# A change to a kernel

A Trainium2 kernel in Tile. Each change is traced through the code before it is run; then its result is given, and at the end why.

## The inputs

From the reference program:

~~~python
D_MODEL = 2048
BATCH = 1
SEQ = 256
DEPTH = 1
CTX_LEN = 256
GRID_W = 64
MIX_WIDTH = D_MODEL
MLSTM_HEAD_DIM = 128
MLSTM_HEADS = (MIX_WIDTH // 2) // MLSTM_HEAD_DIM
MLSTM_WIDTH = MLSTM_HEADS * MLSTM_HEAD_DIM
MLSTM_CHUNK = 128
DIFF_V_DIM = 128
DIFF_QK_DIM = DIFF_V_DIM // 2
DIFF_HEADS = (MIX_WIDTH - MLSTM_WIDTH) // DIFF_V_DIM
DIFF_WIDTH = DIFF_HEADS * DIFF_V_DIM
ROPE_FREQS = DIFF_QK_DIM // 4
ROPE_BASE = 10000.0
Q_BLOCK = 128
D_FF = 5632
CONV_W = 3
N_MOD = 6
EPS = 1e-6
OFF_MQ = 0
OFF_MK = MLSTM_WIDTH
OFF_MV = 2 * MLSTM_WIDTH
OFF_MO = 3 * MLSTM_WIDTH
OFF_MG = 4 * MLSTM_WIDTH
OFF_DQ = OFF_MG + 4 * MLSTM_HEADS
OFF_DK = OFF_DQ + DIFF_HEADS * 2 * DIFF_QK_DIM
OFF_DV = OFF_DK + DIFF_HEADS * 2 * DIFF_QK_DIM
IN_COLS = OFF_DV + DIFF_WIDTH
DEPTH_2 = 2
ROPE_THETA = 10000.0
GQA_HEADS = 8
GQA_KV_HEADS = 2
GQA_GROUP = GQA_HEADS // GQA_KV_HEADS
GQA_HEAD_DIM = 128
GQA_WIDTH = GQA_HEADS * GQA_HEAD_DIM
MLA_HEADS = 8
MLA_NOPE_DIM = 128
MLA_ROPE_DIM = 64
def setup_inputs(seed=0):
    out = dict(first_inputs(seed))
    for name, value in second_inputs(seed + 1).items():
        if name != "x":
            out[name + "_2"] = value
    return out
def setup_inputs(seed=0):
    import zlib
    import numpy as np
    out = dict(_drawn_inputs(seed))
    spreads = {}
    factors = {'g_pre_mix': 4.003,
     'g_post_mix': 3.4,
     'conv_qk_b': 8.0,
     'g_mlstm': 6.493,
     'lambda_q1': 8.0,
     'lambda_k1': 2.952,
     'lambda_q2': 2.944,
     'g_diff': 4.935,
     'g_pre_ffn': 2.818,
     'g_post_ffn': 3.78,
     'conv_ffn_b': 7.447,
     'ctx_2': 4.299,
     'b_ada_2': 8.0,
     'norm_g_2': 8.0,
     'q_gain_2': 8.0,
     'k_gain_2': 8.0,
     'cq_gain_2': 8.0,
     'ckv_gain_2': 8.0,
     'w_uq_2': 3.735,
     'final_g_2': 2.911}
    for name, (base, spread) in spreads.items():
        noise = np.random.default_rng([zlib.crc32(name.encode()), seed]).standard_normal(out[name].shape)
        drawn = base * np.exp(spread * noise) if base else spread * noise
        out[name] = __import__('jax').numpy.asarray(drawn.astype(out[name].dtype))
    for name, factor in factors.items():
        out[name] = (out[name] * factor).astype(out[name].dtype)
    return out
~~~

## The kernel

This version passes the check below. Parts that the changes do not touch are left out, as marked.

~~~python
from collections import deque
import numpy as np
import concourse.bass as bass
from concourse import mybir
F32 = mybir.dt.float32
F32R = mybir.dt.float32r
AF = mybir.ActivationFunctionType
ALU = mybir.AluOpType
AX = mybir.AxisListType
EPS = 1e-6
D = 2048
KT = 16
# ... lines 13 to 58 left out
    def ap(self, *dims):
        a = self.arena.tile[:, self.o:self.o + self.n]
        if len(dims) == 2:
            a = a.rearrange("p (a b) -> p a b", b=dims[1])
        elif len(dims) == 3:
            a = a.rearrange("p (a b c) -> p a b c", b=dims[1], c=dims[2])
        return a
    def free(self):
        self.arena.give(self)
# ... lines 68 to 70 left out
class HL:
# ... lines 72 to 74 left out
    def H(self, k, n):
        return self.v[0][:, k:k + n, :]
    def L(self, k, n):
        return self.v[1][:, k:k + n, :]
    def get(self, k, t0, n):
        return self.v[0][:, k, t0:t0 + n], self.v[1][:, k, t0:t0 + n]
    def free(self):
        for b in self.b:
            b.free()
class Prog:
# ... lines 85 to 93 stand in the diff
        owner = {}
# ... lines 95 to 111 left out
        hl = {}
        st = {"dma": 0, "split": 0}
# ... lines 114 to 116 left out
                tile = self.wf.tile([128, 2048], F32, name="wf")
# ... lines 118 to 137 left out
        for i, s in enumerate(self.steps):
            if s[0] in "ug":
# ... lines 140 to 146 left out
                    s[4](h, lo)
# ... lines 148 to 177 stand in the diff
    def cc(self, name, *dims):
# ... lines 179 to 192 left out
    def mm(self, out, lhsT, rhs, start=True, stop=True):
        self.nc.tensor.matmul(out, lhsT=lhsT, rhs=rhs, start=start, stop=stop)
# ... lines 195 to 197 left out
    def ps(self, tag, *dims):
        t = (self.pside3 if tag == "s3" else self.pside).tile([128, 512], F32, name=tag)
        if len(dims) == 2:
            return t[:, :dims[0] * dims[1]].rearrange("p (a b) -> p a b", b=dims[1])
        if len(dims) == 3:
            return t[:, :dims[0] * dims[1] * dims[2]].rearrange("p (a b c) -> p a b c", b=dims[1], c=dims[2])
        return t
    def split2(self, h_out, l_out, src):
        self.nc.scalar.copy(out=h_out, in_=src)
        self.nc.vector.tensor_tensor(out=l_out, in0=src, in1=h_out, op=ALU.subtract)
    def tok_slab(self, mat, u0, pairs, hT, tbs, evict, ncols=512):
        acc = {}
        n = len(pairs)
        for i, pr in enumerate(pairs):
            def fn(H, L, i=i, pr=pr):
                h3 = H.rearrange("p (a b) -> p a b", b=ncols)
                l3 = L.rearrange("p (a b) -> p a b", b=ncols)
                for tb in tbs:
                    if i == 0:
                        acc[tb] = self.pmm.tile([128, 512], F32, name="mm")
                    o = acc[tb][:, :ncols]
                    for j in range(2):
                        xh, xl = hT(2 * pr + j, tb * 128, 128)
                        self.mm(o, xh, h3[:, j], i == 0 and j == 0, False)
                        self.mm(o, xh, l3[:, j], False, False)
# ... lines 223 to 229 stand in the diff
        n = len(kts)
        nb = (nft + per - 1) // per
        for i, ks in enumerate(kts):
            def fn(H, L, i=i, ks=ks):
                h3 = H[:, :len(ks) * nft * 128].rearrange("p (a b) -> p a b", b=nft * 128)
                l3 = L[:, :len(ks) * nft * 128].rearrange("p (a b) -> p a b", b=nft * 128)
                for b in range(nb):
                    if i == 0:
                        acc[b] = self.pmm.tile([128, 512], F32, name="mm")
                    for f in range(b * per, min(nft, b * per + per)):
                        o = acc[b][:, (f % per) * T:(f % per) * T + T]
                        for j, k in enumerate(ks):
                            xh, xl = hT(k, t0, T)
                            wh, wl = h3[:, j, f * 128:f * 128 + 128], l3[:, j, f * 128:f * 128 + 128]
                            self.mm(o, wh, xh, i == 0 and j == 0 and f == b * per, False)
                            self.mm(o, wh, xl, False, False)
# ... lines 246 to 270 stand in the diff
    def gemv_feat(self, s, use):
        f = self.pgv.tile([128, 512], F32, name="gv")[:, :8].rearrange("p (a b) -> p a b", b=2)
        for j in range(4):
            self.mm(f[:, j, :], s[:, j * 128:(j + 1) * 128], self.cc("sel"))
        use(f)
    def mod_pair(self, mat, group, pair, cs, bias, gname, dst, token=None):
        def done(s):
# ... lines 278 to 284 left out
            if token:
                self.tokens.add(token)
        return self.gemv(mat, group, cs, bias, done)
    def mod_row(self, mat, group, slab, cs, bias, dst, post=None, token=None):
        def done(s):
            f = self.pgv.tile([128, 512], F32, name="gv")
            self.mm(f[0:2, :], self.cc("sel"), s)
            r = self.gsb.tile([128, 512], F32, name="gsb")
            if post is None:
                self.nc.scalar.copy(out=r[0:2, :], in_=f[0:2, :])
            else:
                p = self.gsb.tile([128, 512], F32, name="gsb")
# ... lines 297 to 313 left out
    def record(self, fn):
        keep, self.steps = self.steps, []
        fn()
        got, self.steps = self.steps, keep
        return got
    def build(self):
        tc, nc, a = self.tc, self.nc, self.a
        self.pools = []
        def P(name, bufs=1, side="left", **k):
# ... lines 323 to 329 left out
        const = P("const")
        self.wf = P("wf", self.wf_bufs)
# ... lines 332 to 334 left out
        self.biasp = P("bias", 1)
        self.gsb = P("gsb", 2)
        self.pgv = P("pgv", 1, space=PSUM)
        self.pmm = P("pmm", 4, side="right", space=PSUM)
        self.pside = P("pside", 1, space=PSUM)
# ... lines 340 to 346 stand in the diff
        self.cs = const.tile([128, 16, 32], F32, name="cs")
        self.sq = const.tile([128, 2, 4], F32, name="sq")
        self.sqc = const.tile([128, 2, 4], F32, name="sqc")
        self.rsc = const.tile([128, 2], F32, name="rsc")
        self.cwh = const.tile([128, 48], F32, name="cwh")
        self.cbh = const.tile([128, 16], F32, name="cbh")
# ... lines 353 to 359 stand in the diff
        nc.vector.tensor_scalar(out=self.cwh, in0=self.cc("cqw"), scalar1=0.5, scalar2=None, op0=ALU.mult)
# ... lines 361 to 380 left out
    def first_mixer(self):
# ... lines 382 to 385 left out
        dq = pd.tile([128, 2, 1024], F32, name="dq")
        dk = pd.tile([128, 4, 1024], F32, name="dk")
# ... lines 388 to 438 left out
        def group(pair):
            st = self.mod_pair("wmod", pair, pair, self.cs, bmod, "g_pre_mix", self.mod)
# ... lines 441 to 447 stand in the diff
            if ci == 0:
                nc.scalar.copy(out=dst, in_=src)
# ... lines 450 to 459 left out
        def heads():
            g = self.cvt.tile([128, 1024], F32, name="gm", bufs=1)
            nc.gpsimd.dma_start(out=g, in_=a["g_mlstm"].to_broadcast([128, 1024]))
            def out_gate():
                nc.vector.tensor_scalar(out=g, in0=g, scalar1=0.5, scalar2=None, op0=ALU.mult)
                for tb in range(2):
# ... lines 466 to 471 stand in the diff
                self.push(after_heads)
            self.push(out_gate)
# ... lines 474 to 476 left out
        for ci, prs in enumerate(CHUNKS):
# ... lines 478 to 481 left out
            def gate_slab():
                nonlocal unit
                self.feat_slab("win", unit, [[k for ks in kts for k in ks]], 1, hT, 512,
                               lambda b, p, ci=ci, last=ci == len(CHUNKS) - 1: (acc(ci, gp, p), gates_ready() if last else None))
                unit += 1
# ... lines 487 to 490 left out
                    def ev(b, p, s=s, ci=ci):
                        f = s * 4 + b * per
                        acc(ci, dst[:, f:f + per, :].rearrange("p a b -> p (a b)"), p)
                        if after:
                            for g in range(f, f + per):
                                after(g)
# ... lines 497 to 501 left out
                    def ev(tb, p, s=s, ci=ci):
                        if heads:
                            acc(ci, dst[:, tb, 4 * s:4 * s + 4, 0:128], p.rearrange("p (a b) -> p a b", b=128))
                        else:
                            acc(ci, dst[:, tb - tbs[0], s * 512:s * 512 + 512], p)
# ... lines 507 to 523 left out
            else:
                self.v(start_mlstm)
# ... lines 526 to 532 stand in the diff
        def oT(kt, t0, n):
            H, L = ot["m" if kt < 8 else "d"]
# ... lines 535 to 539 left out
        def split_heads(src, key, tb, g):
            p = self.ps("s2", 4, 128)
            for k in range(4):
                self.tr(p[:, k, :], src[:, tb, (4 * g + k) * 128:(4 * g + k) * 128 + 128])
            H, L = ot[key]
            self.split2(H[:, 4 * g:4 * g + 4, tb * 128:tb * 128 + 128], L[:, 4 * g:4 * g + 4, tb * 128:tb * 128 + 128], p)
        def after_d_part():
            def fn():
                self.release(self.cvt, hp)
                xpool = P("X")
                self.X = xpool.tile([128, 2, D], F32, name="X")
# ... lines 551 to 556 left out
                for g in range(2):
                    for tb in range(2):
                        split_heads(mo, "m", tb, g)
            return fn
# ... lines 561 to 567 stand in the diff
                    self.release(scr["pool"], pd)
                    fa = P("F", side="right").tile([128, F_SIZE], F32, name="F")
                    self.F = Arena(fa, F_SIZE, F32)
                    self.gg = self.F.alloc(D)
# ... lines 572 to 579 stand in the diff
        def y_evict(half):
            def ev(tb, p, s):
                o = self.X[:, tb, s * 512:s * 512 + 512]
                if half == 0:
                    nc.scalar.copy(out=o, in_=p)
                else:
                    nc.vector.tensor_tensor(out=o, in0=o, in1=p, op=ALU.add)
                    self.sumsq(o, self.sq[:, tb, s:s + 1])
            return ev
        for half in range(2):
            def slabs():
                for s in range(4):
                    self.tok_slab("wout", half * 16 + s * 4, [4 * half + p for p in range(4)], oT, [0, 1],
                                  lambda tb, p, s=s, half=half: y_evict(half)(tb, p, s))
# ... lines 594 to 603 stand in the diff
            self.load_row(self.gg.ap(), "ga1", 0)
# ... lines 605 to 618 left out
    def sumsq(self, src, out):
        j = self.gsb.tile([128, 512], F32, name="gsb")
        self.nc.scalar.activation(out=j[:, :src.shape[1]], in_=src, func=AF.Square, accum_out=out)
# ... lines 622 to 626 left out
    def load_row(self, out, key, v):
        self.nc.gpsimd.dma_start(out=out, in_=self.gate_rows[key][v:v + 1, :].to_broadcast([128, D]))
    def push_diff(self, dq, dk, dv, scr, after):
# ... lines 630 to 632 left out
        T = lambda name, *s, bufs=2: pool.tile([128] + list(s), F32, name=name, bufs=bufs)
# ... lines 634 to 659 left out
        def turn(x, g, tag):
            p = self.ps(tag, 4, 128)
            for k in range(4):
# ... lines 663 to 675 stand in the diff
            for c in range(2):
                self.mm(s[c].rearrange("p (a b) -> p a b", b=128), dq[64 * c:64 * c + 64, t, h * 128:h * 128 + 128],
# ... lines 678 to 693 left out
            q = self.ps("s2", 4, 128)
# ... lines 695 to 711 left out
        def item(i):
            if i < 16:
                scores(*jobs[i])
            if 1 <= i < 17:
                turn_p(*jobs[i - 1])
# ... lines 717 to 723 stand in the diff
            w = self.cwh[:, 3 * (ft0 + g):3 * (ft0 + g) + 3]
# ... lines 725 to 729 left out
            for o, i, k in ((slice(1, 256), slice(0, 255), 0), (slice(0, 255), slice(1, 256), 2)):
                nc.vector.scalar_tensor_tensor(out=t3[:, :, o], in0=p3[:, :, i], scalar=w[:, k:k + 1], in1=t3[:, :, o],
# ... lines 732 to 738 stand in the diff
        I, F, B, W = t(512), t(512), t(512), t(512)
        G = keep.tile([64, 512], F32, name="mG")
        TM = keep.tile([128, 10, 64], F32, name="mTM")
# ... lines 742 to 745 left out
        bias = self.cc("b_gate")
        rows = (slice(0, 32), slice(32, 64))
        order = ((0, 1, 2, 3), (1, 0, 3, 2))
# ... lines 749 to 796 left out
        def turn():
            p = self.ps("s0", 8, 64)
            p2 = self.ps("s1", 8, 64)
# ... lines 800 to 805 left out
            self.mm(p2.rearrange("p a b -> p (a b)")[:, 256:512], one, DX)
# ... lines 807 to 814 stand in the diff
        return self.n_uid
    def mlstm_heads(self, mq, mk, mv, mo, G, TM, DB, pool):
        nc = self.nc
        T = lambda name, *s, bufs=1: pool.tile([128] + list(s), F32, name=name, bufs=bufs)
        ks = 128.0 ** -0.5
# ... lines 820 to 822 left out
            kt = self.ps("s0", 4, 128)
            for c in range(4):
                self.tr(kt[:, c, :], mk[:, h, c * 128:c * 128 + 128])
            s = self.ps("s1", 2, 128)
            for c in range(2):
                self.mm(s[:, c, :], mk[:, h, 256 + c * 128:384 + c * 128], mq[:, h, c * 128:c * 128 + 128])
            gb = self.ps("s2", 2, 256)
# ... lines 830 to 850 left out
            u = [self.ps("s0"), self.ps("s1")]
# ... lines 852 to 866 left out
            b0, b1, b2 = self.ps("s2"), self.ps("s0"), self.ps("s1")
# ... lines 868 to 896 left out
        def norms(h):
            hh, r = sh.pop(("n", h))
# ... lines 899 to 914 stand in the diff
        nc = self.nc
        def pair_fn(p):
# ... lines 917 to 927 left out
            if p == 7:
# ... lines 929 to 936 stand in the diff
        nc, a = self.nc, self.a
        st = {}
# ... lines 939 to 990 left out
        def all_pieces():
            f0 = 0
            u0 = 0
            for pc, n in enumerate(PIECES):
# ... lines 995 to 1009 left out
                for s in range(4):
                    def ev(tb, p, s=s, pc=pc, last=last):
# ... lines 1012 to 1016 left out
                        if last:
                            self.sumsq(o, self.sq[:, tb, s:s + 1])
# ... lines 1019 to 1025 stand in the diff
        def update():
# ... lines 1027 to 1039 left out
    def push_load_build(self, src, rs, mods, v, dst, token):
        nc = self.nc
        st = {}
        def load(p):
            b = self.F.alloc(512)
            nc.gpsimd.dma_start(out=b.ap(2, 256), in_=src[:, :, 256 * p:256 * p + 256].rearrange("t p c -> p t c"))
            st[p] = b
        def pair_fn(p):
# ... lines 1048 to 1063 left out
            st[p].free()
# ... lines 1065 to 1072 stand in the diff
        self.kv = {}
# ... lines 1074 to 1079 left out
        def lat_start(l):
            rs = [self.rstd(self.sq[:, t, 0:1], 1, D) for t in range(2)]
            m["h"] = self.hl(16, 256)
# ... lines 1083 to 1106 stand in the diff
            for t in range(2):
                r = self.rstd4(self.sq[:, t, :], D)
                x = self.X[:, t, :]
# ... lines 1110 to 1116 stand in the diff
        pairs = list(range(8))
# ... lines 1118 to 1120 left out
        kv = self.kv.setdefault((l, who), {})
        F = self.F_alloc
# ... lines 1123 to 1142 left out
        def heads_turn(x, n, dst, tag):
            p = self.ps(tag, n, 128)
            for h in range(n):
# ... lines 1146 to 1151 stand in the diff
                nc.scalar.copy(out=kv["v"].ap(2, 256)[:, t], in_=p[:, 256:512])
# ... lines 1153 to 1168 stand in the diff
                if i == 0 and b == 0:
                    s[name] = F(2048)
                o = s[name].ap(8, 256)[:, 4 * i + 2 * b:4 * i + 2 * b + 2, :].rearrange("p a b -> p (a b)")
                nc.scalar.activation(out=o, in_=p, func=AF.Tanh, scale=0.5)
                nc.vector.scalar_tensor_tensor(out=o, in0=o, scalar=1.0, in1=p, op0=ALU.add, op1=ALU.mult)
            self.feat_slab(w, u0, kts, 4, hT, 256, ev)
        def c_slab(u0, name, gname):
# ... lines 1176 to 1184 left out
            def item(t, b):
# ... lines 1186 to 1193 left out
                b.free()
# ... lines 1195 to 1202 stand in the diff
            p = self.ps(tag)[:, 0:256]
# ... lines 1204 to 1209 left out
        def kr_slab():
            def ev(b, p):
# ... lines 1212 to 1218 stand in the diff
        def attn_gqa():
            self.push(lambda: s.__setitem__("oa", self.hl(8, 256)))
# ... lines 1221 to 1227 stand in the diff
                if l == 0 and not lat:
# ... lines 1229 to 1234 left out
        cq = lambda kt, t0, n: s["cq"].get(kt, t0, n)
        ckv = lambda kt, t0, n: s["ckv"].get(kt, t0, n)
        ck = [[0, 1], [2, 3]]
        def uq_rope():
            def ev(b, p):
                if b == 0:
                    s["qr"] = F(1024)
                o = s["qr"].ap(4, 256)[:, 2 * b:2 * b + 2, :]
# ... lines 1243 to 1249 stand in the diff
                s["qn", 2 * i + b] = F(512)
                nc.scalar.copy(out=s["qn", 2 * i + b].ap(), in_=p)
            self.feat_slab("wuq_%d" % l, 2 + 2 * i, ck, 4, cq, 256, ev)
        def uk(i):
            def ev(b, p):
                kv["kn", 2 * i + b] = F(512)
                nc.scalar.copy(out=kv["kn", 2 * i + b].ap(), in_=p)
            self.feat_slab("wukv_%d" % l, 2 * i, ck, 4, ckv, 256, ev)
        def uv(i):
            def ev(t, p):
                for b in range(2):
                    if t == 0:
                        kv["vm", 2 * i + b] = F(512)
# ... lines 1263 to 1271 stand in the diff
                return [(s["qn", h // 2].ap(2, 256)[:, h % 2, t * 128:t * 128 + 128], lambda K: K["kn", h // 2].ap(2, 256)[:, h % 2, :]),
                        (s["qr"].ap(4, 256)[r, h // 2, t * 128:t * 128 + 128], lambda K: K["r"].ap()[r])]
            v = lambda h: [K["vm", h // 2].ap(2, 2, 128)[:, h % 2, t, :] for K in keys for t in range(2)]
            def end(h):
# ... lines 1276 to 1296 stand in the diff
            kr_slab()
# ... lines 1298 to 1300 left out
            for i in range(2):
                uk(i)
# ... lines 1303 to 1337 stand in the diff
        sh = {}
# ... lines 1339 to 1356 left out
        def turn(h):
            pt = sh["t"].ap(nk // 128, 256)
            for t in range(2):
                x = self.ps("s%d" % (2 + t), nk // 128, 128)
                for k in range(nk // 128):
                    self.tr(x[:, k, :], sh["p"][t].ap()[:, k * 128:k * 128 + 128])
                nc.scalar.copy(out=pt[:, :, t * 128:t * 128 + 128], in_=x)
        def values(h):
# ... lines 1365 to 1367 left out
            for k, vv in enumerate(vs):
                self.mm(x, vv, pt[:, k, :], k == 0, k == len(vs) - 1)
# ... lines 1370 to 1434 stand in the diff
    for i, (kts, cols) in enumerate(units):
# ... lines 1436 to 1486 left out
def lay_out(i):
    i = {k: np.asarray(v) for k, v in i.items()}
    o = {}
    c512 = lambda s: range(s, s + 512)
    pairs = [[2 * p, 2 * p + 1] for p in range(8)]
# ... lines 1492 to 1511 left out
        units.append(([k for p in prs for k in pairs[p]], list(gcol)))
# ... lines 1513 to 1532 left out
    for l in range(2):
# ... lines 1534 to 1544 left out
        o["wuq_%d" % l] = pack_units(w, [(p, list(col[512 * s:512 * s + 512])) for s in (2, 0, 1) for p in pairs[:2]])
# ... lines 1546 to 1552 stand in the diff
    put("c", fm(i["c"][0]))
# ... lines 1554 to 1598 left out
~~~

## The check

Each version is built for the chip and then run in the instruction-level simulator with its race detector on. The run must end, and the outputs must be finite and agree with the reference within bounds. A version can fail by a data race, a semaphore race, a deadlock, NaN or inf, wrong values, a read of memory that it has not written, or a refusal by the build. The simulator fills memory that was never written with NaN and refuses most reads of bytes that still belong to an earlier tile. Tile gives a tile its slot at its first write; tiles of one tag take their slots in the order in which the code first writes them, while other ready work may be reordered; a deadlock over slots is found when the kernel is built.

## Change 1, to the kernel above

~~~diff
--- before.py
+++ after.py
@@ -85,9 +85,9 @@
     def __init__(self, tc, aps, dbg=None):
         self.tc, self.nc, self.a, self.dbg = tc, tc.nc, aps, dbg or {}
         self.steps = []
-        self.q = deque()
-        self.rate = 1.0
-        self.credit = 0.0
+        self.qs = {}
+        self.ready = {}
+        self.clock = 0.0
         self.tokens = set()
     def run(self):
         tiles = []
@@ -148,30 +148,55 @@
                 else:
                     s[3](raw[owner[i]])
                     used(owner[i])
-                self.credit += self.rate
-                while self.credit >= 1.0:
-                    self.credit -= 1.0
-                    if self.q:
-                        self.q.popleft()()
+                self.clock += s[5] if s[0] == "u" else 1.0
+                self.pump()
             elif s[0] == "v":
                 s[1]()
             elif s[0] == "need":
                 while s[1] not in self.tokens:
-                    self.q.popleft()()
-        while self.q:
-            self.q.popleft()()
+                    q = next((q for q in self.qs if any(x[0] == s[1] for x in self.qs[q])), None)
+                    q = q or next(q for q in ["a"] + list(self.qs) if self.qs.get(q))
+                    self.pop(q)
+                    self.pump()
+        for q in list(self.qs):
+            self.flush(q)
+    def push(self, fn, delay=0.0, pe=0.0, q="a"):
+        d = self.qs.setdefault(q, deque())
+        if not d:
+            self.ready[q] = self.clock + delay
+        d.append((fn, delay, pe))
+    def push_token(self, t, q="a"):
+        self.push(t, 0.0, 0.0, q)
+    def push_wait(self, t, q="a"):
+        self.push(("wait", t), 0.0, 0.0, q)
+    def blocked(self, q):
+        f = self.qs[q][0][0]
+        return isinstance(f, tuple) and f[1] not in self.tokens
+    def pop(self, q):
+        d = self.qs[q]
+        fn, _, pe = d.popleft()
+        if isinstance(fn, str):
+            self.tokens.add(fn)
+        elif isinstance(fn, tuple):
+            assert fn[1] in self.tokens
+        else:
+            fn()
+        self.clock += pe
+        if d:
+            self.ready[q] = self.clock + d[0][1]
+    def pump(self):
+        n = 0
+        for q in list(self.qs):
+            while self.qs[q] and self.ready[q] <= self.clock and n < 3 and not self.blocked(q):
+                n += 0 if isinstance(self.qs[q][0][0], (str, tuple)) else 1
+                self.pop(q)
+    def flush(self, q):
+        while self.qs.get(q):
+            self.pop(q)
     def v(self, fn):
         self.steps.append(("v", fn))
     def need(self, token):
         self.steps.append(("need", token))
-    def set_rate(self, r):
-        def fn():
-            self.rate = r
-        self.v(fn)
-    def push(self, fn):
-        self.q.append(fn)
-    def push_token(self, t):
-        self.q.append(lambda: self.tokens.add(t))
     def dump(self, name, ap):
         if name in self.dbg:
             self.nc.gpsimd.dma_start(out=self.dbg[name], in_=ap)
@@ -223,7 +248,7 @@
                         self.mm(o, xl, h3[:, j], False, i == n - 1 and j == 1)
                     if i == n - 1:
                         evict(tb, acc.pop(tb))
-            self.steps.append(("u", mat, u0 + i, 1024, fn))
+            self.steps.append(("u", mat, u0 + i, 1024, fn, len(tbs) * 6 * ncols / 2400))
     def feat_slab(self, mat, u0, kts, nft, hT, T, evict, t0=0):
         per = 512 // T
         acc = {}
@@ -246,25 +271,24 @@
                             self.mm(o, wl, xh, False, i == n - 1 and j == len(ks) - 1 and f == min(nft, b * per + per) - 1)
                     if i == n - 1:
                         evict(b, acc.pop(b))
-            self.steps.append(("u", mat, u0 + i, len(ks) * nft * 128, fn))
+            self.steps.append(("u", mat, u0 + i, len(ks) * nft * 128, fn, nft * len(ks) * 3 * T / 2400))
     def gemv(self, mat, group, cs, bias, done):
         st = {}
         out = []
         def tile_fn(raw, i):
             if i == 0:
-                st["b"] = self.biasp.tile([1, 512], F32, name="bias")
-                self.nc.gpsimd.dma_start(out=st["b"], in_=bias[group:group + 1, :])
+                st["b"] = self.biasp.tile([2, 512], F32, name="bias")
+                self.nc.gpsimd.dma_start(out=st["b"], in_=bias[group:group + 1, :].to_broadcast([2, 512]))
                 st["a"] = self.pgv.tile([128, 512], F32, name="gv")
             a = st["a"]
             for j in range(4):
                 self.mm(a[32 * j:32 * j + 32, :], cs[:, 4 * i + j, :], raw[:, j * 512:(j + 1) * 512],
-                        i == 0, i == 3 and j > 0)
+                        i == 0, i == 3)
             if i == 3:
-                self.mm(a[0:32, :], self.one32[:, :], st["b"], False, True)
                 s = self.gsb.tile([128, 512], F32, name="gsb")
                 self.nc.scalar.copy(out=s, in_=a)
-                st["s"] = s
-                self.q.appendleft(lambda: done(s))
+                self.nc.gpsimd.tensor_tensor(out=s[0:2], in0=s[0:2], in1=st["b"], op=ALU.add)
+                self.push(lambda: done(s), 4.0, 0.3, "gv")
         for i in range(4):
             out.append(("g", mat, group * 4 + i, lambda raw, i=i: tile_fn(raw, i)))
         return out
@@ -340,7 +364,6 @@
         self.dram = P("dram", 1, space=bass.MemoryType.DRAM)
         self.tables = []
         self.mhalf = const.tile([128, 8], F32, name="mhalf")
-        self.one32 = const.tile([1, 32], F32, name="one32")
         self.ssq = const.tile([128, 4], F32, name="ssq")
         self.mod = const.tile([128, 16, 2, 2], F32, name="mod")
         self.modf = const.tile([128, 16, 2, 2], F32, name="modf")
@@ -353,7 +376,6 @@
         self.gate_rows = {k: self.dram.tile([2, D], F32, name="row_" + k) for k in ("ga1", "ga2", "l0", "l1")}
         self.xc_dram = self.dram.tile([2, 128, D], F32, name="xc_dram")
         nc.vector.memset(self.mhalf, -0.5)
-        nc.vector.memset(self.one32, 1.0)
         self.load_table(const, "cv1", CV1)
         self.load_table(const, "cc1", CC1)
         self.set_cs("c", "c_ctx")
@@ -441,7 +463,8 @@
             last = st[-1]
             def fn(raw):
                 last[3](raw)
-                self.q.insert(1, lambda: (build(pair), self.tokens.add("hT%d" % pair)))
+                self.push(lambda: build(pair), 1.0, 0.9, "gv")
+                self.push_token("hT%d" % pair, "gv")
             st[-1] = last[:3] + (fn,)
             return st
         def acc(ci, dst, src):
@@ -466,6 +489,7 @@
                     nc.scalar.activation(out=mo[:, tb], in_=mo[:, tb], func=AF.Tanh, scale=0.5)
                     nc.vector.scalar_tensor_tensor(out=mo[:, tb], in0=mo[:, tb], scalar=1.0, in1=g, op0=ALU.add, op1=ALU.mult)
             def go():
+                self.flush("g")
                 self.release(mg["gates"])
                 mg["heads"] = P("mheads", 2, side="right")
                 self.mlstm_heads(mq, mk, mv, mo, *mg["g"], mg["heads"])
@@ -526,7 +550,6 @@
                 self.steps += self.record(m_part)
                 self.v(lambda: heads())
                 side = [s for g in range(6) for s in self.mod_pair("wmod", 12 + g, g, self.cs, bmod, "g_pre_ffn", self.modf)]
-                self.set_rate(1.0)
                 self.steps += self.spread(self.record(d_part), side)
         ot = {}
         scr = {}
@@ -561,7 +584,7 @@
         def after_diff(h, tb):
             if h % 4 == 3 and tb == 1:
                 for t in range(2):
-                    self.push(lambda t=t: split_heads(dq, "d", t, h // 4))
+                    self.push(lambda t=t: split_heads(dq, "d", t, h // 4), 3.0, 0.5, "d")
             if h == 7 and tb == 1:
                 def fn():
                     self.dump("do", dq)
@@ -572,8 +595,8 @@
                     self.xld = [self.F.alloc(D) for _ in range(2)]
                     for t in range(2):
                         nc.gpsimd.dma_start(out=self.xld[t].ap(), in_=a["x"][t])
-                self.push(fn)
-                self.push_token("doT")
+                self.push(fn, 0, 0, "d")
+                self.push_token("doT", "d")
         self.need("mlstm_done")
         self.v(after_d_part())
         self.ysq = {}
@@ -594,10 +617,8 @@
             if half == 0:
                 side = [s for g in range(6, 8) for s in self.mod_pair("wmod", 12 + g, g, self.cs, bmod, "g_pre_ffn", self.modf)]
                 side += [s for g in range(4) for s in self.mod_row("wmod", 8 + g, g, self.cs, bmod, self.gate_rows["ga1"], a["g_post_mix"])]
-                self.set_rate(0.6)
                 self.steps += self.spread(self.record(slabs), side)
                 self.need("doT")
-                self.set_rate(1.0)
             else:
                 self.steps += self.record(slabs)
         def update():
@@ -663,13 +684,16 @@
                 self.tr(p[:, k, :], x[:, (4 * g + k) * 128:(4 * g + k) * 128 + 128])
             nc.scalar.copy(out=x[:, 512 * g:512 * g + 512], in_=p.rearrange("p a b -> p (a b)"))
         self.push(lams)
-        for g in range(2):
-            self.push(lambda g=g: (turn(dk[:, 0], g, "s0"), turn(dk[:, 1], g, "s1")))
-        for t in range(2):
-            self.push(lambda t=t: rope(dk[:, 2 + t], t))
-            self.push(lambda t=t: rope(dq[:, t], t))
-            self.push(lambda t=t: (turn(dk[:, 2 + t], 0, "s0"), turn(dk[:, 2 + t], 1, "s1")))
-            self.push(lambda t=t: (turn(dq[:, t], 0, "s0"), turn(dq[:, t], 1, "s1")))
+        self.push(lambda: rope(dk[:, 2], 0))
+        self.push(lambda: (turn(dk[:, 0], 0, "s0"), turn(dk[:, 1], 0, "s1")), 0, 0.9)
+        self.push(lambda: rope(dq[:, 0], 0))
+        self.push(lambda: (turn(dk[:, 0], 1, "s0"), turn(dk[:, 1], 1, "s1")), 2, 0.9)
+        self.push(lambda: rope(dk[:, 3], 1))
+        self.push(lambda: (turn(dk[:, 2], 0, "s0"), turn(dk[:, 2], 1, "s1")), 2, 0.9)
+        self.push(lambda: rope(dq[:, 1], 1))
+        self.push(lambda: (turn(dq[:, 0], 0, "s0"), turn(dq[:, 0], 1, "s1")), 2, 0.9)
+        self.push(lambda: (turn(dk[:, 3], 0, "s0"), turn(dk[:, 3], 1, "s1")), 2, 0.9)
+        self.push(lambda: (turn(dq[:, 1], 0, "s0"), turn(dq[:, 1], 1, "s1")), 2, 0.9)
         sh = {}
         def scores(h, t):
             s = [self.ps("s0"), self.ps("s1")]
@@ -717,7 +741,7 @@
             if i >= 2:
                 values(*jobs[i - 2])
         for i in range(18):
-            self.push(lambda i=i: item(i))
+            self.push(lambda i=i: item(i), 2.5, 2.6)
     def conv_push(self, dst, T, ft0):
         nc = self.nc
         def item(g):
@@ -732,7 +756,7 @@
                                                op0=ALU.mult, op1=ALU.add)
             nc.scalar.activation(out=p, in_=t, func=AF.Tanh)
             nc.vector.scalar_tensor_tensor(out=p, in0=p, scalar=1.0, in1=t, op0=ALU.add, op1=ALU.mult)
-        return lambda g: self.push(lambda: item(g))
+        return lambda g: self.push(lambda: item(g), 0.5)
     def mlstm_gates(self, gp, pool, keep):
         nc = self.nc
         t = lambda n: pool.tile([64, n], F32, name="mg%d" % self.uid())
@@ -807,8 +831,8 @@
             nc.scalar.copy(out=TM[:, 0:8, :], in_=p)
             nc.vector.tensor_copy(TM[:, 8:10, :], p2[:, 0:2, :])
             nc.vector.tensor_copy(DB, p2[:, 4:8, :])
-        for f in (one_pass, sums, maxima, weights, turn):
-            self.push(f)
+        for f, d in ((one_pass, 0), (sums, 1), (maxima, 1), (weights, 2), (turn, 6)):
+            self.push(f, d, 0.2, "g")
         return G, TM, DB
     def uid(self):
         self.n_uid = getattr(self, "n_uid", 0) + 1
@@ -899,16 +923,11 @@
             for c in range(2):
                 o = mo[:, c, h * 128:h * 128 + 128]
                 nc.vector.scalar_tensor_tensor(out=o, in0=hh[:, c], scalar=r[:, c:c + 1], in1=o, op0=ALU.mult, op1=ALU.mult)
-        def both(*fs):
-            self.push(lambda: [f() for f in fs])
         for h in range(8):
-            self.push(lambda h=h: scores(h))
-            self.push(lambda h=h: states(h))
-            if h:
-                both(lambda h=h: outs(h), lambda h=h: norms(h - 1))
-            else:
-                self.push(lambda h=h: outs(h))
-        self.push(lambda: norms(7))
+            self.push(lambda h=h: scores(h), 2.5, 1.7)
+            self.push(lambda h=h: states(h), 4.5, 1.3)
+            self.push(lambda h=h: (outs(h), norms(h - 1) if h else None), 3.0, 1.8)
+        self.push(lambda: norms(7), 3.0)
     def hl(self, n, T):
         return HL(self, n, T)
     def push_build(self, src, rs, mods, v, dst, bufs, token, now=False):
@@ -929,8 +948,8 @@
                 for b in bufs[0] + bufs[1]:
                     b.free()
         for p in range(8):
-            self.push(lambda p=p: pair_fn(p))
-        self.push_token(token)
+            self.push(lambda p=p: pair_fn(p), 1.5, 0.5, "b")
+        self.push_token(token, "b")
     def scratch(self, n, k=2):
         return [self.F.alloc(n) for _ in range(k)]
     def ffn(self):
@@ -1019,7 +1038,6 @@
                     self.tok_slab("wdn", u0, list(range(n // 2)), st_a, [0, 1], ev)
                     u0 += n // 2
                 f0 += n
-        self.set_rate(1.0)
         body = self.record(all_pieces)
         cut = max(i for i, s in enumerate(body) if s[0] == "u" and s[1] == "wup")
         self.steps += self.spread(body[:cut], side) + body[cut:]
@@ -1065,8 +1083,8 @@
             if p == 7:
                 st["h"].free()
         for p in range(8):
-            self.push(lambda p=p: pair_fn(p))
-        self.push_token(token)
+            self.push(lambda p=p: pair_fn(p), 3.0, 0.5, "b")
+        self.push_token(token, "b")
     def second(self):
         nc, a = self.nc, self.a
         m = {}
@@ -1083,24 +1101,19 @@
             self.push_build(lambda t, p: self.X[:, t, 256 * p:256 * p + 256], [r[:, 0:1] for r in rs], (self.mod, self.modf)[l], 0,
                             m["h"], (self.scratch(512), self.scratch(512)), "h%d" % l)
         self.need("hc0")
-        ctx = self.record(lambda: self.mixer(0, "ctx", m, "hc"))
+        ctx = self.record(lambda: self.mixer(0, "ctx", m, "hc", half=lambda: lat_start(0)))
         self.steps += self.spread(ctx, side)
-        self.steps += self.record(lambda: self.mix_out(0, "ctx"))
-        self.v(lambda: lat_start(0))
         self.need("h0")
-        self.mixer(0, "lat", m, "h")
         def ctx1():
             r = self.rstd4c
             m["hc"] = self.hl(16, 256)
             self.push_load_build(self.xc_dram, [r[t][:, 0:1] for t in range(2)], self.modf, 1, m["hc"], "hc1")
-        self.v(ctx1)
-        self.mix_out(0, "lat")
+        self.mixer(0, "lat", m, "h", half=ctx1)
         self.need("hc1")
         self.v(lambda: lat_start(1))
         self.mixer(1, "ctx", m, "hc", full=False)
         self.need("h1")
         self.mixer(1, "lat", m, "h")
-        self.mix_out(1, "lat")
         def last():
             fg = self.F.alloc(D)
             nc.gpsimd.dma_start(out=fg.ap(), in_=a["final_g"].to_broadcast([128, D]))
@@ -1110,7 +1123,7 @@
                 nc.vector.scalar_tensor_tensor(out=x, in0=x, scalar=r[:, 0:1], in1=fg.ap(), op0=ALU.mult, op1=ALU.mult)
                 nc.sync.dma_start(out=self.out[t], in_=x)
         self.v(last)
-    def mixer(self, l, who, m, key, full=True):
+    def mixer(self, l, who, m, key, full=True, half=None):
         nc = self.nc
         lat = who == "lat"
         hT = lambda kt, t0, n: m[key].get(kt, t0, n)
@@ -1146,6 +1159,7 @@
                 self.tr(p[:, h, :], x[:, h])
             nc.scalar.copy(out=dst, in_=p)
         def kv_slab():
+            bs = []
             def ev(t, p):
                 if t == 0:
                     kv["k"], kv["v"] = F(512), F(512)
@@ -1153,16 +1167,25 @@
                 b = F(256)
                 nc.scalar.copy(out=b.ap(), in_=p[:, 0:256])
                 self.push(lambda: heads_norm(b.ap(2, 128), 2, gains(1), t))
-                self.push(lambda: (heads_turn(b.ap(2, 128), 2, kv["k"].ap(2, 256)[:, :, t * 128:t * 128 + 128], "s0"), b.free()))
+                bs.append(b)
+                if t == 1:
+                    for u in range(2):
+                        self.push(lambda u=u: (heads_turn(bs[u].ap(2, 128), 2, kv["k"].ap(2, 256)[:, :, u * 128:u * 128 + 128], "s0"),
+                                               bs[u].free()), 3.0, 0.3)
             self.tok_slab(w, 0, pairs, hT, [0, 1], ev)
         def q_slab(i):
+            bs = []
             def ev(t, p):
                 if t == 0 and i == 0:
                     s["q"] = F(2048)
                 b = F(512)
                 nc.scalar.copy(out=b.ap(), in_=p)
                 self.push(lambda: heads_norm(b.ap(4, 128), 4, gains(0), t))
-                self.push(lambda: (heads_turn(b.ap(4, 128), 4, s["q"].ap(8, 256)[:, 4 * i:4 * i + 4, t * 128:t * 128 + 128], "s1"), b.free()))
+                bs.append(b)
+                if t == 1:
+                    for u in range(2):
+                        self.push(lambda u=u: (heads_turn(bs[u].ap(4, 128), 4, s["q"].ap(8, 256)[:, 4 * i:4 * i + 4, u * 128:u * 128 + 128], "s1"),
+                                               bs[u].free()), 4.0, 0.5)
             self.tok_slab(w, 8 + 8 * i, pairs, hT, [0, 1], ev)
         def gate_slab(u0, name, i):
             def ev(b, p):
@@ -1195,8 +1218,8 @@
             def push():
                 s[name] = self.hl(4, 256)
                 for t, b in later:
-                    self.push(lambda t=t, b=b: item(t, b))
-                self.push_token("%s%d%s" % (name, l, who))
+                    self.push(lambda t=t, b=b: item(t, b), 2.5, 0.5, "c")
+                self.push_token("%s%d%s" % (name, l, who), "c")
             self.tok_slab(w, u0, pairs, hT, [0, 1], ev)
             return push
         def rotate(x, raw, tag):
@@ -1212,7 +1235,7 @@
                 kv["r"] = F(256)
                 nc.scalar.copy(out=kv["r"].ap(), in_=p[:, 0:256])
                 if lat:
-                    self.push(lambda: rotate(kv["r"].ap(), kv["r"].ap(), "s2"))
+                    self.push(lambda: rotate(kv["r"].ap(), kv["r"].ap(), "s2"), 1.0, 0.4, "c")
             self.feat_slab(w, 56, [list(range(8)), list(range(8, 16))], 1, hT, 256, ev)
         def free_h():
             m[key].free()
@@ -1221,7 +1244,8 @@
             keys = [self.kv[l, "ctx"], kv] if lat else [kv]
             q = lambda h, t: [(s["q"].ap(8, 256)[:, h, t * 128:t * 128 + 128], lambda K, h=h: K["k"].ap(2, 256)[:, h // 4, :])]
             v = lambda h: [K["v"].ap(2, 256)[:, t, (h // 4) * 128:(h // 4) * 128 + 128] for K in keys for t in range(2)]
-            self.push_attention(8, q, keys, v, 128.0 ** -0.5, lambda h: s["ga"].ap(8, 256)[:, h, :], lambda: s["oa"], 0, lambda h: None)
+            self.push_attention(q, keys, v, 128.0 ** -0.5, lambda h: s["ga"].ap(8, 256)[:, h, :], lambda: s["oa"], lambda h: None,
+                                4.3)
             def end():
                 s["q"].free()
                 s["ga"].free()
@@ -1243,7 +1267,7 @@
                 nc.scalar.copy(out=o.rearrange("p a b -> p (a b)"), in_=p)
                 if lat:
                     for k in range(2):
-                        self.push(lambda k=k: rotate(o[:, k], o[:, k], "s%d" % (2 + k)))
+                        self.push(lambda k=k: rotate(o[:, k], o[:, k], "s%d" % (2 + k)), 1.0, 0.4, "c")
             self.feat_slab("wuq_%d" % l, 0, ck, 4, cq, 256, ev)
         def uq_nope(i):
             def ev(b, p):
@@ -1263,9 +1287,9 @@
                     nc.scalar.copy(out=kv["vm", 2 * i + b].ap(2, 2, 128)[:, :, t, :],
                                    in_=p[:, 256 * b:256 * b + 256].rearrange("p (a b) -> p a b", b=128))
             self.tok_slab("wukv_%d" % l, 4 + 2 * i, [0, 1], ckv, [0, 1], ev)
-        def attn_mla(i):
-            if i == 0:
-                self.push(lambda: s.__setitem__("ob", self.hl(8, 256)))
+        def attn_mla():
+            self.push(lambda: self.flush("c"))
+            self.push(lambda: s.__setitem__("ob", self.hl(8, 256)))
             keys = [self.kv[l, "ctx"], kv] if lat else [kv]
             def q(h, t):
                 r = slice(64 * (h % 2), 64 * (h % 2) + 64)
@@ -1276,21 +1300,23 @@
                 if h % 2 == 0:
                     return
                 s["qn", h // 2].free()
+                if h == 1:
+                    self.tokens.add("pair0%d%s" % (l, who))
                 if l == 0 and not lat:
                     return
                 for K in keys:
                     K["kn", h // 2].free()
                     K["vm", h // 2].free()
-            self.push_attention(4, lambda h, t: q(h + 4 * i, t), keys, lambda h: v(h + 4 * i), 192.0 ** -0.5,
-                                lambda h: s["gb"].ap(8, 256)[:, h + 4 * i, :], lambda: s["ob"], 4 * i, lambda h: end(h + 4 * i))
-            if i == 1:
-                def fin():
-                    s["gb"].free()
-                    s["qr"].free()
-                    if not (l == 0 and not lat):
-                        for K in keys:
-                            K["r"].free()
-                self.push(fin)
+            self.push_attention(q, keys, v, 192.0 ** -0.5, lambda h: s["gb"].ap(8, 256)[:, h, :], lambda: s["ob"], end,
+                                6.0, "uv%d%s" % (l, who))
+            def fin():
+                s["gb"].free()
+                s["qr"].free()
+                if not (l == 0 and not lat):
+                    for K in keys:
+                        K["r"].free()
+            self.push(fin)
+            self.push_token("mla%d%s" % (l, who))
         self.o = s
         if not full:
             kv_slab()
@@ -1303,35 +1329,36 @@
                 uv(i)
             self.v(lambda: s["ckv"].free())
             return
-        self.set_rate(1.0)
         kv_slab()
         q_slab(0)
         q_slab(1)
         gate_slab(24, "ga", 0)
+        self.v(attn_gqa)
         gate_slab(32, "ga", 1)
-        self.v(attn_gqa)
         self.v(c_slab(40, "ckv", "ckvg%d" % l))
         self.v(c_slab(48, "cq", "cqg%d" % l))
         kr_slab()
+        gate_slab(58, "gb", 0)
         self.need("gqa%d%s" % (l, who))
-        self.set_rate(1.0)
-        gate_slab(58, "gb", 0)
         gate_slab(66, "gb", 1)
         self.v(free_h)
         self.need("cq%d%s" % (l, who))
         uq_rope()
-        for i in range(2):
-            uq_nope(i)
-            uk(i)
-            uv(i)
-            self.v(lambda i=i: attn_mla(i))
-            self.set_rate(2.0)
-        self.v(lambda: (s["cq"].free(), s["ckv"].free()))
-        self.v(lambda: self.push_token("mla%d%s" % (l, who)))
-        self.set_rate(1.0)
+        uq_nope(0)
+        uk(0)
+        uv(0)
+        self.v(attn_mla)
+        out = self.mix_out(l, who, half)
+        out[0]()
+        uq_nope(1)
+        self.need("pair0%d%s" % (l, who))
+        uk(1)
+        uv(1)
+        self.v(lambda: (self.tokens.add("uv%d%s" % (l, who)), s["cq"].free(), s["ckv"].free()))
+        out[1]()
     def F_alloc(self, n):
         return self.F.alloc(n)
-    def push_attention(self, nh, q, keys, v, scale, gate, o, o0, end):
+    def push_attention(self, q, keys, v, scale, gate, o, end, pe, wait=None):
         nc = self.nc
         F = self.F_alloc
         nk = len(keys) * 256
@@ -1370,65 +1397,82 @@
             ob = sh["o"].ap()
             nc.vector.scalar_tensor_tensor(out=ob, in0=x, scalar=0.5, in1=gate(h), op0=ALU.mult, op1=ALU.mult)
             O = o()
-            self.split2(O.H(o0 + h, 1)[:, 0], O.L(o0 + h, 1)[:, 0], ob)
+            self.split2(O.H(h, 1)[:, 0], O.L(h, 1)[:, 0], ob)
             end(h)
         def item(i):
             if i >= 2:
                 values(i - 2)
-            if 1 <= i < nh + 1:
+            if 1 <= i < 9:
                 turn(i - 1)
-            if i < nh:
+            if i < 8:
                 scores(i)
-            if i == nh + 1:
+            if i == 9:
                 for b in sh["p"] + [sh["t"], sh["o"]]:
                     b.free()
-        for i in range(nh + 2):
-            self.push(lambda i=i: item(i))
-    def mix_out(self, l, who):
+        for i in range(10):
+            if i == 4 and wait:
+                self.push_wait(wait)
+            self.push(lambda i=i: item(i), 4.0 if nk == 512 else 3.5, nk / 512 * pe)
+    def mix_out(self, l, who, half=None):
         nc, a = self.nc, self.a
         lat = who == "lat"
-        self.need("mla%d%s" % (l, who))
         s = self.o
         st = {}
         def oT(kt, t0, n):
             return (s["oa"] if kt < 8 else s["ob"]).get(kt % 8, t0, n)
-        def start():
-            st["g"] = self.F.alloc(D)
-            self.load_row(st["g"].ap(), "l%d" % l, 0 if lat else 1)
+        def load(part, sl):
+            c = slice(sl * 512, sl * 512 + 512)
+            g = self.F.alloc(512)
+            nc.gpsimd.dma_start(out=g.ap(), in_=self.gate_rows["l%d" % l][(0 if lat else 1):(1 if lat else 2), c].to_broadcast([128, 512]))
+            x = None
             if not lat:
-                st["x"] = self.F.alloc(2 * D)
-                for t in range(2):
-                    nc.gpsimd.dma_start(out=st["x"].ap(2, D)[:, t], in_=a["ctx2"][t])
-        self.v(start)
-        for sl in range(4):
-            def ev(t, p, sl=sl):
+                x = self.F.alloc(1024)
+                src = self.xc_dram if part else a["ctx2"]
+                nc.gpsimd.dma_start(out=x.ap(2, 512), in_=src[:, :, c].rearrange("t p c -> p t c"))
+            st[part, sl] = (g, x)
+        order = [(k, i) for k in range(2) for i in range(4)]
+        def slab(i):
+            part, sl = order[i]
+            if i == 0:
+                self.v(lambda: load(0, 0))
+            if i == 4:
+                self.need("mla%d%s" % (l, who))
+                if half:
+                    self.v(half)
+            def ev(t, p):
                 c = slice(sl * 512, sl * 512 + 512)
-                x = (self.X if lat else st["x"].ap(2, D))[:, t, c]
-                b = self.F.alloc(512)
-                nc.vector.tensor_tensor(out=b.ap(), in0=p, in1=st["g"].ap()[:, c], op=ALU.mult)
-                nc.vector.tensor_tensor(out=x, in0=x, in1=b.ap(), op=ALU.add)
-                b.free()
-                self.sumsq(x, (self.sq if lat else self.sqc)[:, t, sl:sl + 1])
-            self.tok_slab("wout2_%d" % l, 8 * sl, list(range(8)), oT, [0, 1], ev)
+                g, xb = st[part, sl]
+                x = self.X[:, t, c] if lat else xb.ap(2, 512)[:, t]
+                b = self.gsb.tile([128, 512], F32, name="gsb")
+                nc.vector.tensor_tensor(out=b, in0=p, in1=g.ap(), op=ALU.mult)
+                nc.vector.tensor_tensor(out=x, in0=x, in1=b, op=ALU.add)
+                if part == 1:
+                    self.sumsq(x, (self.sq if lat else self.sqc)[:, t, sl:sl + 1])
+                if not lat:
+                    nc.gpsimd.dma_start(out=self.xc_dram[t, :, c], in_=x)
+                if t == 1:
+                    g.free()
+                    if xb:
+                        xb.free()
+            if i < 7:
+                self.v(lambda n=order[i + 1]: load(*n))
+            self.tok_slab("wout2_%d" % l, 16 * part + 4 * sl, [4 * part + k for k in range(4)], oT, [0, 1], ev)
         def end():
-            for b in (st["g"], s["oa"], s["ob"]):
+            for b in (s["oa"], s["ob"]):
                 b.free()
             if not lat:
-                for t in range(2):
-                    nc.gpsimd.dma_start(out=self.xc_dram[t], in_=st["x"].ap(2, D)[:, t])
                 self.rstd4c = []
                 for t in range(2):
                     r = self.rstd4(self.sqc[:, t, :], D)
                     nc.vector.tensor_copy(self.sqc[:, t, 0:1], r[:, 0:1])
                     self.rstd4c.append(self.sqc[:, t, :])
-                st["x"].free()
             elif l == 0:
                 for t in range(2):
                     q = self.small.tile([128, 8], F32, name="rs")
                     nc.gpsimd.tensor_tensor(out=q[:, 0:2], in0=self.sq[:, t, 0:2], in1=self.sq[:, t, 2:4], op=ALU.add)
                     nc.gpsimd.tensor_tensor(out=self.sq[:, t, 0:1], in0=q[:, 0:1], in1=q[:, 1:2], op=ALU.add)
             self.dump("xl%d%s" % (l, who), self.X if lat else self.X)
-        self.v(end)
+        return (lambda: slab(0)), lambda: ([slab(i) for i in range(1, 8)], self.v(end))
 def pack_units(w, units):
     n = (len(units) + 1) // 2
     out = np.zeros((n, 128, 2, 1024), np.float32)
@@ -1546,7 +1590,7 @@
         w = i["w_ukv_2"][l]
         col = np.concatenate([np.arange(128) + 256 * h for h in range(8)] + [128 + np.arange(128) + 256 * h for h in range(8)])
         o["wukv_%d" % l] = pack_units(w, [(p, list(col[512 * s:512 * s + 512])) for s in (0, 1, 2, 3) for p in pairs[:2]])
-        o["wout2_%d" % l] = pack_units(i["w_out_2"][l], [(p, c512(512 * s)) for s in range(4) for p in pairs])
+        o["wout2_%d" % l] = pack_units(i["w_out_2"][l], [(p, c512(512 * s)) for ps in (pairs[:4], pairs[4:]) for s in range(4) for p in ps])
     got = {}
     def put(name, x):
         got[name] = x.reshape(128, -1)
~~~

### Trace

1. Inventory, in diff order.
 - `Prog`: one deque becomes named queues `a`, `gv`, `g`, `d`, `b`, `c`, with a clock, delays, wait entries and `flush`.
 - Slabs: step tuples gain a sixth field.
 - `gemv`: bias tile [1,512] becomes [2,512]; `one32` is gone; the bias is added on GpSimd; `done` goes to `gv`.
 - First mixer: build goes to `gv`; `go` flushes `g`; head splits go to `d`; the diff turns are reordered.
 - Gates, heads and builds: delays and queues only.
 - Second part: `mix_out` moves inside `mixer`; `half` hooks are added; turns are grouped by slab.
 - MLA attention becomes one run of eight heads with a wait at item 4.
 - `mix_out`: two K-halves, `xc_dram` as intermediate for ctx, `gsb` for products.
 - `wout2` is repacked.

2. `gemv` numbers. For each j the four matmuls i=0..3 write `a[32*j:32*j+32]` with start at i=0 and stop at i=3. The Trainium skill's PSUM page scopes `first_mm` clearing to bank × quadrant, so the four starts do not clear one another. Row group 0 formerly received the bias in all 32 rows. Now `s[0:2]` receives it in SBUF after the copy of `a`. Both operands are SBUF, start at partition 0 and are [2,512], which GpSimd may access. The consumer in `mod_row` multiplies by `sel`, whose result has two rows, `f[0:2, :]`. Whether `sel` picks rows 0 and 1 of each group is set by left-out lines; two output rows fit it.

3. Can the `gv` delay produce a slot cycle? `gsb` has two slots and `pgv` one. A row's `done` writes f, then r, with p before r if `post` is given. If s2 existed before a post row's done(s1), r would need s2's slot, s2 would need f2, and f2 would need f1 released. For row groups, s1 is pushed at clock c. Three plain g steps and the finishing g of s1 bring the clock to c+4 before s2's last step, and interleaved slab units add 2.56 each (2*6*512/2400). done(s1) is therefore ready first, and an `a` item uses only part of the three pops allowed. This closes for the spread rows.

4. The first mixer also puts `build` on `gv`, with delay 1.0 and pe 0.9. With only g steps, group 1's done pops at c+4 and its build one step later. Done 2 then gets its four-unit delay counted from that pop, so s3 is made while s2 is unread: two tiles in two slots. The lag grows by about one clock per group. By hand, a third outstanding s needs about eight groups with no break. Chunk 0's `need` drains the queue by token, and slab units stand between chunks. The chunk list is left out; the shown structure breaks the run.

5. Tokens. `need` searches every queue for an entry equal to the token, otherwise pops `a`. `hT` sits in `gv`, `cq` in `c`, `h0` and `hc1` in `b`. `doT` enters `d` only after item 17, and until then `a` is popped. `pair0` is set inside `end(1)`, reached by `values(1)` in item 3. The wait entry stands before item 4, so popping `a` never meets the assertion on the wait. `mla` is needed only at slab 4, after the `uv` token is added.

6. MLA operands. Items 0..3 run scores for heads 0..3: `qn` 0,1 and `kn` 0,1 from `uq_nope(0)`, `uk(0)`. Item 4 reads `qn[2]`, `kn[2]`, written before `uv` is added. Rotations are on `c`, and `self.flush("c")` precedes item 0. The first-half values use `vm` 0,1 from `uv(0)`. The unordered-rotation suspicion closes on that flush.

7. GQA now starts before `gate_slab(32, "ga", 1)`. Does `values(4)` read gate head 4 too early? That is item 6. The slab has eight units of 4*2*3*256/2400=2.56, and eviction runs in the eighth, after 17.9 of unit clock. For ctx the item delay is 3.5, and the pe of the attention items moves clock and readiness together. Item 6 needs at least 7*3.5=24.5 other clock. Side g steps add 1 each; about half a step per unit gives 4, making 22. An item also starts only at step ends, so roughly one fits per two units. For lat the delay is 4.0 and the side steps are gone: 28 against 17.9. This closes with margin, unless the side list is far denser than the estimate.

8. Projection. Pack order is (4 pairs) × s × p, so the unit is 16*part + 4*sl + k, as indexed by `16 * part + 4 * sl` and `[4 * part + k ...]`. Part 1 gives kt 8..15, hence `ob`. Slab 0 uses only `oa`, complete because `need("gqa...")` stands earlier. The last slab is unit 28..31 of 32.

9. `xc_dram`. For ctx, slab (0,0) stores columns 0..511. `load(1,0)` is issued at i=3, before slab 3, and reads those columns. Slab (1,3) reads what slab (0,3) stored, loaded at i=6. The Trainium skill's DMA page warns that two DMAs on one queue are not ordered. Here the tensor is a pool tile, and the framework tracks the write-read dependency and emits the wait. `ctx1` reads after ctx `mix_out` is traced.

10. Gate rows. Does the ctx `load(0,0)` read row `l0` before it is written, now that `mix_out` lies inside the spread? The side list of `second` is left out. Slab 0 comes around 70% of the spread, so `l0` groups placed first, or in the FFN side, would be written. That is the least visible point; no printed line shows a late one.

11. `half`. `lat_start(0)` runs at slab 4 after MLA ends; X and `sq` are not touched by ctx, which uses `sqc`. Its eight builds (delay 1.5) finish within sixteen following units, and `need("h0")` covers the rest. Live words there: `oa`+`ob` 8192, h 8192, ctx keys 5376, scratch 2048, loads 3072, about 26.9k. The lat mixer already holds more than that during GQA, with h, `oa`, q, one gate, a latent, keys and the attention buffers. For lat, `ctx1` follows `free_h`, so 8192 words were returned.

12. Closures and order. `bs[u]` binds u by default, and the lists are per slab. X is updated by part 0, then part 1; `sumsq` runs only for part 1, so the squares are of final values. The b tile in `gsb` is produced and consumed in the same eviction, so one free slot suffices beside a waiting s.

13. Diff reorder. Each of `dk` 2, 3 and `dq` 0, 1 is roped before its turn, and all twelve turns remain. Splits on `d` for heads 0..3 start at item 9 rather than after item 17; they read finished head columns, and later items write columns of other heads. The allocation of `ot["d"]` is left out; splits follow diff items in any case.

14. Weighing. No printed line gives a certain fault. The riskiest new access is the ctx read of `gate_rows["l0"]` inside the spread, followed by the timing margin of gate head 4, which the 3.5 delay against 2.56 units closes. The projection, tokens and waits all line up. The forecast is that the version passes, with residual risk in an early read or a slot cycle.

Verdict before the run: it passes the check (chance of passing: 70 in 100).

### Result

The version deadlocked.

~~~text
DeadlockException: Deadlock detected!
Tile gv_4782 (needed by I-4783, InstMatmult from kernel.py::219) is waiting for a slot of tag 'gv' (without tag= or offset=, a tile's tag is its name) of pool 'pgv' (bufs=1); all of that tag's slots are held by gv_4775.
Tile wf_4797 (needed by I-4798, InstDMACopy from kernel.py::118) is waiting for a slot of tag 'wf' (without tag= or offset=, a tile's tag is its name) of pool 'wf' (bufs=3); all of that tag's slots are held by wf_4725, wf_4780, wf_4795.
If the tiles on a line above must be live at the same time, raise bufs= for their tag or give some of them another tag.
  line 1639, in kernel: with tile.TileContext(nc) as tc:
~~~

## Trying a fix

Pool `pgv` has one slot, and I-4783 cannot write gv_4782 while gv_4775 holds it. Numbers 4776 to 4779 fit the four i=0 matmuls of a `gemv` accumulator; gv_4782 is then likely the `f` of the previous group's `done`. The blocked wf_4797 is likely downstream. Formerly `appendleft` ran `done` right after its group. Now `self.push(lambda: done(s), 4.0, 0.3, "gv")` lets it run inside the next group: with bare g steps at c+4, after i=2; with slab units between, already after i=0. So `f` stands in code order before the matmuls that must finish `a`. Step 3 compared `done` only with the next `s`. The repair tried here empties `gv` before each new accumulator. `pgv`, `pmm` and the side tags likely leave no spare bank. Flushing in `gemv` covers both `mod_pair` and `mod_row`.

~~~diff
--- before.py
+++ after.py
@@ -278,4 +278,5 @@
         def tile_fn(raw, i):
             if i == 0:
+                self.flush("gv")
                 st["b"] = self.biasp.tile([2, 512], F32, name="bias")
                 self.nc.gpsimd.dma_start(out=st["b"], in_=bias[group:group + 1, :].to_broadcast([2, 512]))
~~~

With `gv` empty at i=0 and refilled only at i=3, after the copy of `a`, no printed `f` can fall inside an open accumulation. The flush also runs a waiting `build` at most slightly earlier than the old order did, and its printed dependence on `done` stays in queue order. Delays survive where enough slab units separate groups. The remaining risk is a later fault that this early deadlock hid, in the rearranged second part. Chance of passing: 66 in 100.

The patched version passed the check.

The run confirms that emptying `gv` before each accumulator removes the deadlock; the patched version was not run on a chip. The patch cures the fault but gives up delay: `done` and any waiting `build` run early, and `build` was not tested apart. Giving `f` a slot outside `pgv` would also remove this wait.

## Why change 1 failed

The rule is one slot in `self.pgv = P("pgv", 1, space=PSUM)` and first writes of a tag in code order. It comes from the code and the stated slot rule, and the run agrees with it. Code order alone does not close a cycle where other ready work may be reordered. For a row without `post` the printed lines close it: `r` waits for `f`, `f` waits for the slot of `a`, and the next `s`, whose copy must read `a` before that slot is free, has its first write after that of `r` in tag `gsb`. Which kind of group stopped the build is not shown, and the lines that would close the cycle for `mod_pair` or explain the `wf` wait are left out. Before the change, at rate 1.0, `self.q.appendleft(lambda: done(s))` ran `done` straight after i == 3, before another accumulator opened.

On a chip. The build stops while the instructions are being ordered, so no program exists and nothing reaches a chip.

The trace in hindsight. Step 3 went wrong. It worked out that "Three plain g steps and the finishing g of s1 bring the clock to c+4 before s2's last step". That is exactly the fatal window, yet the step called it closed. It followed `gsb` and described the `pgv` chain as f2 needing f1. It never listed the next group's `st["a"]`, which is live from i == 0 to i == 3.

Setting `name="gv"` in `gemv` beside `name="gv"` in `gemv_feat` and `mod_row`, with bufs 1, would have shown it. What protected the old 0.6 stretch depends on left-out lines.

Step 4 again tracked only `gsb`, although its own pop "at c+4" falls while the next group's `a` is open. Step 14's "No printed line gives a certain fault" was false for the same reason, and it kept a slot cycle only as residual risk. The early read of `gate_rows` suspected in step 10 is no fault in the patched version, which keeps the place of that load and passes. The flush can move the row writes earlier, so the run does not settle the point for the order without it.

To carry over. When a callback that followed a multi-step accumulation at once is given a delay, list every tile it allocates and check whether the next accumulation of the same tag can be open at its new position, against that tag's `bufs`.
